# A change to a kernel

A Trainium2 kernel in raw Bass. Each change is traced through the code before it is run; then its result is given, and at the end why.

## The inputs

From the reference program:

~~~python
D_MODEL = 1024
BATCH = 1
SEQ = 256
DEPTH = 1
CONV_WIDTH = D_MODEL
CONV_K = 3
RWKV_HEAD = 64
RWKV_HEADS = D_MODEL // RWKV_HEAD
RWKV_WIDTH = RWKV_HEADS * RWKV_HEAD
DECAY_LORA = 64
AAA_LORA = 64
GATE_LORA = 160
N_EXPERTS = 32
TOP_K = 4
D_FF = D_MODEL
SWIGLU_ALPHA = 1.702
SWIGLU_LIMIT = 7.0
MOE_BLOCK = 256
NORM_EPS = 1e-5
GN_EPS = 64e-5
CONV_COLS = 3 * CONV_WIDTH
RWKV_COLS = 3 * RWKV_WIDTH + DECAY_LORA + AAA_LORA + GATE_LORA
GATE_COLS = 2 * D_MODEL
PROJ_COLS = CONV_COLS + RWKV_COLS + GATE_COLS
kernel_name = "hybrid_conv_rwkv7_moe_block"
_drawn_inputs = setup_inputs
def setup_inputs(seed: int = 0) -> dict:
    key = jax.random.key(seed)
    ks = jax.random.split(key, 24)
    L = DEPTH
    nrm = lambda k, shape, scale: jax.random.normal(k, shape, jnp.float32) * scale
    return {
        "x": nrm(ks[0], (BATCH, SEQ, D_MODEL), 1.0),
        "norm_mix_g": 1.0 + nrm(ks[1], (L, D_MODEL), 0.02),
        "w_in": nrm(ks[2], (L, D_MODEL, PROJ_COLS), D_MODEL ** -0.5),
        "conv_w": nrm(ks[3], (L, CONV_K, CONV_WIDTH), CONV_K ** -0.5),
        "shift_mu": jax.random.uniform(ks[4], (L, RWKV_COLS), jnp.float32),
        "decay_w0": jax.random.uniform(ks[5], (L, RWKV_WIDTH), jnp.float32, minval=-6.0, maxval=-1.0),
        "decay_w2": nrm(ks[6], (L, DECAY_LORA, RWKV_WIDTH), 0.1 * DECAY_LORA ** -0.5),
        "iclr_a0": nrm(ks[7], (L, RWKV_WIDTH), 0.5),
        "iclr_a2": nrm(ks[8], (L, AAA_LORA, RWKV_WIDTH), 0.1 * AAA_LORA ** -0.5),
        "gate_g2": nrm(ks[9], (L, GATE_LORA, RWKV_WIDTH), GATE_LORA ** -0.5),
        "k_k": 0.85 + nrm(ks[10], (L, RWKV_WIDTH), 0.02),
        "k_a": 1.0 + nrm(ks[11], (L, RWKV_WIDTH), 0.02),
        "r_k": nrm(ks[12], (L, RWKV_HEADS, RWKV_HEAD), 0.1),
        "ln_x_g": 1.0 + nrm(ks[13], (L, RWKV_WIDTH), 0.02),
        "ln_x_b": nrm(ks[14], (L, RWKV_WIDTH), 0.01),
        "w_out": nrm(ks[15], (L, D_MODEL, D_MODEL), D_MODEL ** -0.5),
        "norm_ffn_g": 1.0 + nrm(ks[16], (L, D_MODEL), 0.02),
        "router_w": nrm(ks[17], (L, D_MODEL, N_EXPERTS), D_MODEL ** -0.5),
        "router_b": nrm(ks[18], (L, N_EXPERTS), 0.01),
        "exp_w1": nrm(ks[19], (L, N_EXPERTS, D_MODEL, 2 * D_FF), D_MODEL ** -0.5),
        "exp_b1": nrm(ks[20], (L, N_EXPERTS, 2 * D_FF), 0.01),
        "exp_w2": nrm(ks[21], (L, N_EXPERTS, D_FF, D_MODEL), D_FF ** -0.5),
        "exp_b2": nrm(ks[22], (L, N_EXPERTS, D_MODEL), 0.01),
        "norm_final_g": 1.0 + nrm(ks[23], (D_MODEL,), 0.02),
    }
def setup_inputs(seed=0):
    import zlib
    import numpy as np
    out = dict(_drawn_inputs(seed))
    spreads = {}
    factors = {'decay_w2': 8.0,
     'k_k': 3.589,
     'k_a': 4.402,
     'ln_x_g': 3.316,
     'ln_x_b': 5.148,
     'exp_b1': 8.0,
     'exp_b2': 8.0,
     'norm_final_g': 2.9}
    for name, (base, spread) in spreads.items():
        noise = np.random.default_rng([zlib.crc32(name.encode()), seed]).standard_normal(out[name].shape)
        drawn = base * np.exp(spread * noise) if base else spread * noise
        out[name] = __import__('jax').numpy.asarray(drawn.astype(out[name].dtype))
    for name, factor in factors.items():
        out[name] = (out[name] * factor).astype(out[name].dtype)
    return out
~~~

## The kernel

This version passes the check below. Parts that the changes do not touch are left out, as marked.

~~~python
from contextlib import ExitStack
import numpy as np
import concourse.bass as bass
from concourse import mybir
ALU = mybir.AluOpType
ACT = mybir.ActivationFunctionType
F32 = mybir.dt.float32
BF16 = mybir.dt.bfloat16
I32 = mybir.dt.int32
U32 = mybir.dt.uint32
AX_X = mybir.AxisListType.X
P = 128
T = 256
D = 1024
TT = T // P
KT = D // P
HEAD = 64
E = 32
TOP = 4
CAP = 64
NORM_EPS, GN_EPS = 1e-5, 64e-5
ALPHA, LIMIT = 1.702, 7.0
KAPPA = float(np.exp(-0.5))
FAR = 1.0e4
COL_GB, COL_GC, COL_XIN = 0, D, 2 * D
COL_R, COL_K, COL_V = 3 * D, 4 * D, 5 * D
COL_LORA = 6 * D
LORA = 288
COL_GATE_CONV = COL_LORA + LORA
# ... lines 30 to 38 stand in the diff
    _n += _w
NCONST = _n
PARAMS = [("norm_mix_g", 8), ("mu_r", 8), ("mu_k", 8), ("mu_v", 8), ("mu_lora", 3), ("w0", 8), ("a0", 8),
          ("k_k", 8), ("k_a", 8), ("r_k", 8), ("ln_g", 8), ("ln_b", 8), ("conv0", 8), ("conv1", 8), ("conv2", 8)]
P_AT, _n = {}, 0
for _name, _w in PARAMS:
    P_AT[_name] = _n
    _n += _w
NPAR = _n
# ... lines 48 to 63 left out
def build(nc, x, w_in, w_out, norm_ffn_g, norm_final_g, w2, a2, g2, router_w, router_b,
          exp_w1, exp_b1, exp_w2, exp_b2, params, consts, out):
    with ExitStack() as ctx:
        def sb(name, shape, dt=F32):
            return ctx.enter_context(nc.sbuf_tensor(name, shape, dt))
        def sem(name):
            return ctx.enter_context(nc.semaphore(name))
        ring = sb("ring", [P, 16, 2048])
# ... lines 72 to 74 left out
        i_XN, i_CS, i_GC, i_GB, i_SW, i_XI, i_G2, i_TMP, i_BON, i_G = range(10)
        flat = lambda i: work[:, i] if i < 7 else ring[:, 5 + i]
        XN, CS, SW, XI, TMP, BON, G = (arr(flat(i)) for i in (i_XN, i_CS, i_SW, i_XI, i_TMP, i_BON, i_G))
        Y = SW
        N_KEPT = NCONST - 144 - 2 * P
        cst = sb("cst", [P, N_KEPT])
        par = sb("par", [P, NPAR])
        inv = sb("inv", [P, 35])
        col = sb("col", [P, 64])
# ... lines 84 to 88 left out
        left0 = sb("left0", [P, D])
        norm_pick, norm_at = left1[:, 0:144], left1[:, 144:144 + 2 * P]
        zb, ub = left0[:, 0:KT * HEAD], left0[:, KT * HEAD:2 * KT * HEAD]
# ... lines 92 to 94 left out
        dec = sb("dec", [P, KT, NCH - 1])
# ... lines 96 to 102 stand in the diff
        temps = (flat(i_GB), spare, ring[:, 4], ring[:, 5])
        mAT, mA, mA2, mL = ([unit(t, i) for t in temps] for i in range(4))
# ... lines 105 to 113 stand in the diff
        y_squared = sem("y_squared")
        y_var = sem("y_var")
        y_root = sem("y_root")
# ... lines 117 to 123 stand in the diff
        h3_left = sem("h3_left")
        group_in = [sem(f"group_in{i}") for i in range(4)]
        w2_half_in = [sem(f"w2_half_in{i}") for i in range(4)]
# ... lines 127 to 133 stand in the diff
        const_rest = sem("const_rest")
# ... lines 135 to 139 left out
        norm_spread = sem("norm_spread")
# ... lines 141 to 146 left out
        dve_chain = sem("dve_chain")
# ... lines 148 to 154 stand in the diff
        blk_shifted = sem("blk_shifted")
# ... lines 156 to 158 left out
        mu_in = sem("mu_in")
# ... lines 160 to 180 left out
        s_made = sem("s_made")
# ... lines 182 to 190 stand in the diff
        b2_split = sem("b2_split")
        b2_used = sem("b2_used")
# ... lines 193 to 211 stand in the diff
        sig_ready = sem("sig_ready")
# ... lines 213 to 215 left out
        y_ready = sem("y_ready")
# ... lines 217 to 228 left out
        LOADS = [0, 1, 2, 0, 1, 2, 0] + [1, 0] * 5 + [2, 1]
        def chunk(n):
            s = 2 * LOADS[n]
# ... lines 232 to 238 stand in the diff
        kinds = [("shifted", b) for b in range(27)]
# ... lines 240 to 267 left out
        GROUP = [8, 12, 4, 0]
# ... lines 269 to 274 left out
        HB = flat(i_XN).rearrange("p (t d) -> p t d", t=TT)
        HN = flat(i_CS).rearrange("p (t d) -> p t d", t=TT)
        XR = HN
        HNT = arr(flat(i_XI))
# ... lines 279 to 283 left out
        b1s = flat(i_G2)[:, 0:1024].bitcast(BF16)
# ... lines 285 to 289 left out
        actb, actT, yb = (flat(i_SW)[:, 512 * i:512 * i + 512] for i in range(3))
# ... lines 291 to 297 left out
        ge = sb("ge", [P, TT, 8])
        gw = sb("gw", [P, TT, E + 1])
        msk = sb("msk", [P, TT, E], BF16)
        aboveb = flat(i_G2)[:, 1536:1600].bitcast(BF16)
        onesb = flat(i_G2)[:, 1600:1664].bitcast(BF16)
        sel1f = flat(i_G2)[:, 1664:1728]
        gcol = sb("gcol", [P, KT])
        rk = sb("rk", [P, TT, E + 1])
        hot = hots[:].rearrange("p (t e k) -> p t e k", t=TT, k=TOP)
        cnt = sb("cnt", [P, 8])
        rounds = sb("rounds", [P, 1], I32)
        sel = sb("sel", [P, TT, CAP], BF16)
        gsel = gsels[:].rearrange("p (t n) -> p t n", t=TT)
        oh = sb("oh", [3 * E, CAP], BF16)
        block = ctx.enter_context(nc.Block())
        @block.sync
# ... lines 314 to 321 stand in the diff
                    sp.wait_ge(dve_e[3], 11)
                elif n >= 3:
                    sp.wait_ge(blk_done, blocks_until(buffer_before(n)))
                s, _ = chunk_in(n)
                if n < NIN:
                    at = 0
                    for c0, width in stream[n]:
# ... lines 329 to 334 stand in the diff
                                 w_out[0].rearrange("(k p) n -> p k n", p=P)[:, :, c0:c0 + CHUNK]).then_inc(s, 16)
                if n == 1:
                    sp.dma_start(flat(i_GB)[0:64, 0:D], w2[0]).then_inc(lora_in, 16)
                    sp.dma_start(flat(i_GB)[64:128, 0:D], a2[0]).then_inc(lora_in, 16)
                    sp.dma_start(flat(i_GB)[:, D:2 * D], g2[0, 0:P]).then_inc(lora_in, 16)
# ... lines 340 to 350 left out
            def load_w1(e, u, j, half=None):
                src = exp_w1[0, bass.ds(e, 1), j * 4 * P:(j + 1) * 4 * P, :]
                g = group(u, j)
                if half is None:
                    dst = ring[:, GROUP[g]:GROUP[g] + 4, :].rearrange("p s n -> p (s n)")
# ... lines 356 to 361 left out
            def load_w2(e, u, j):
                g = group(u, 2)
                src = exp_w2[0, bass.ds(e, 1), j * 4 * P:(j + 1) * 4 * P, :].rearrange(
                    "a (p s) n -> p (a s n)", s=4)
                dst = ring[:, GROUP[g] + 2 * j:GROUP[g] + 2 * j + 2, :].rearrange("p s n -> p (s n)")
# ... lines 367 to 404 left out
            for t in range(TT):
                sp.wait_ge(out_ready, t + 1)
                sp.dma_start(out[0, t * P:(t + 1) * P, :], HB[:, t, :]).then_inc(out_done, 16)
            sp.wait_ge(out_done, 16 * TT)
# ... lines 409 to 427 stand in the diff
                    kind, m = kinds[b - 2]
# ... lines 429 to 436 left out
            def project(b):
                n, c0, width = blocks[b]
                bank_free(b)
# ... lines 440 to 445 stand in the diff
                last.then_inc(blk_done, 1)
# ... lines 447 to 754 left out
            OUT = ((4, 5), (0, 1))
            def out_product(t, half, k0, n=4):
                s, v = chunk_in(NIN + half)
                pe.wait_ge(s, v)
                for k in range(k0, k0 + n):
                    if t + half == 0:
                        pe.wait_ge(conv_added, k + 1)
# ... lines 762 to 781 stand in the diff
                return last
# ... lines 783 to 802 stand in the diff
            pe.wait_ge(sel_ready, 1)
            for k in range(KT):
# ... lines 805 to 816 stand in the diff
                        for s in range(3):
                            last = mm(ps[6][:, k * CAP:(k + 1) * CAP], H3[:, t, s, every_fourth(k)],
                                      sel[:, t, :], start=t + s == 0, stop=t + s == 3)
# ... lines 820 to 852 stand in the diff
# ... lines 853 to 855 left out
                    for part in range(2):
# ... lines 857 to 868 left out
                    last = nc.tensor.transpose(ps[4][:, c * P:(c + 1) * P], actb[:, every_fourth(c)], C("ident"))
# ... lines 870 to 872 left out
                    last = nc.tensor.transpose(ps[7][:, t * P:(t + 1) * P], gsel[:, t, :], C("ident"))
# ... lines 874 to 880 left out
                for j in range(4):
# ... lines 882 to 885 left out
                    for i in range(2):
                        k = 2 * j + i
                        lhs = actT[:, (k % 4) * P + (k // 4) * CAP:(k % 4) * P + (k // 4) * CAP + CAP]
                        for half in range(2):
                            last = mm(ps[7][64 * half:64 * half + 64, :], lhs,
# ... lines 891 to 896 stand in the diff
                with pe.Fori(0, E // 4) as i:
                    for u in range(4):
                        expert(r, i, u)
            pe.wait_ge(y_ready, n_rounds * E + 1)
            for t in range(TT):
                for half in range(2):
                    last = mm(ps[2 * t + half][:, :], gts[64 * half:64 * half + 64, t * P:(t + 1) * P],
                              yb[64 * half:64 * half + 64, :], start=False, stop=False, skip_group_check=True)
                last.then_inc(last_sum, 1)
# ... lines 906 to 911 stand in the diff
                act.wait_ge(x_in[t], 16)
                af(flat(i_SW)[:, 0:D], flat(i_G2)[:, t * D:(t + 1) * D], ACT.Square,
                   accum_out=col[:, t:t + 1]).then_inc(act_rms, 1)
# ... lines 915 to 928 stand in the diff
                if bias is None:
                    af(o, src, ACT.Copy).then_inc(lora_copied, 1)
                else:
                    af(o, src, ACT.Sigmoid, bias=bias).then_inc(lora_copied, 1)
# ... lines 933 to 938 left out
            act.dma_start(gcol[:], norm_ffn_g[0].rearrange("(k p) -> p k", p=P),
                          allow_slow_non_contiguous=True).then_inc(late_in, 16)
# ... lines 941 to 1007 left out
            def turned(c, i, dst):
                act.wait_ge(pe_f[c], 4 + i)
                af(dst[:, :, toks(c)], by_m(ps[BANK_B[c]][:, :]), ACT.Copy).then_inc(act_f[c], 1)
# ... lines 1011 to 1106 left out
            act.dma_start(gffn, norm_ffn_g[0:1, :].partition_broadcast(P)).then_inc(gffn_in, 16)
# ... lines 1108 to 1112 left out
            take_gc(6)
# ... lines 1114 to 1149 stand in the diff
            part(2, 1)
            act.wait_ge(h3_cast, 6)
            act.dma_start(gfin, norm_final_g.partition_broadcast(P)).then_inc(gfin_in, 16)
            act.wait_ge(rounds_in, 1)
            n_rounds = act.value_load(rounds[0:1, 0:1], min_val=1, max_val=4)
            with act.Fori(0, n_rounds) as r:
                with act.Fori(0, E) as e:
                    it = r * E + e
                    act.wait_ge(glu_ready, it + 1)
                    af(sig, glu, ACT.Sigmoid, scale=ALPHA).then_inc(sig_ready, 1)
                    act.wait_ge(gathered, it + 2)
                    af(xe, ps[6][:, :], ACT.Copy).then_inc(xe_ready, 1)
# ... lines 1162 to 1169 stand in the diff
            ptt, pcp = nc.gpsimd.tensor_tensor, nc.gpsimd.tensor_copy
            by_m = lambda t: t.rearrange("p (m n) -> p m n", m=KT)
            def first_e(c):
                pool.wait_ge(dve_e[c], 1)
# ... lines 1174 to 1180 stand in the diff
            pool.wait_ge(b1_split, 1)
            ptt(b1f[0:nb, :], b1f[0:nb, :], b1s[0:nb, :], ALU.subtract).then_inc(b1_split, 1)
# ... lines 1183 to 1185 left out
            pcp(b1s[E:2 * E, :], b1m[E:2 * E, :]).then_inc(b1_split, 1)
# ... lines 1187 to 1222 left out
            def left(t, s_):
                pool.wait_ge(h3_cast, 3 * t + s_ + 1)
                ptt(h3tmp[t], HN[:, t, :] if s_ == 0 else h3tmp[t], H3[:, t, s_, :], ALU.subtract).then_inc(h3_left, 1)
            left(0, 0)
            left(0, 1)
            pool.wait_ge(wout_done, 2 * TT)
            nc.gpsimd.memset(yb, 0.0).then_inc(y_ready, 1)
            nc.gpsimd.memset(gts, 0.0).then_inc(gt_ready, 1)
# ... lines 1231 to 1239 stand in the diff
            linked = [0]
            def link(ins):
                linked[0] += 1
                ins.then_inc(dve_chain, 1)
                v.wait_ge(dve_chain, linked[0])
            def per_feature(name, n=T):
                return par[:, P_AT[name]:P_AT[name] + KT].unsqueeze(2).to_broadcast([P, KT, n])
            def root_mean(src, dst, signal):
                ts(col[:, dst:dst + 2], col[:, src:src + 2], 1.0 / D, NORM_EPS, ALU.mult, ALU.add).then_inc(signal, 1)
            nc.vector.memset(col[:, 30:31], NORM_EPS)
            link(nc.vector.memset(col[:, 31:32], GN_EPS))
            v.wait_ge(act_rms, 2)
# ... lines 1252 to 1263 stand in the diff
            for i, n in enumerate(("mu_k", "mu_r", "mu_v", "k_a")):
                link(ts(inv[:, 3 + 8 * i:11 + 8 * i], par[:, P_AT[n]:P_AT[n] + 8], -1.0, 1.0, ALU.mult, ALU.add))
            v.sem_inc(dve_rms, 1)
# ... lines 1267 to 1296 left out
            v.sem_inc(dve_step, 1)
            shift(12)
            v.wait_ge(norm_root, 1)
            nc.vector.reciprocal(nrm, nrm).then_inc(norm_inv, 1)
            shift(13)
            v.wait_ge(factor_made, KT)
# ... lines 1303 to 1309 stand in the diff
                    last = tt(KK[:, m, :], KK[:, m, :], ps[4 + g][:, T * i:T * i + T], ALU.mult)
            link(last)
            v.sem_inc(dve_step, 1)
# ... lines 1313 to 1549 left out
            gate_in(7)
# ... lines 1551 to 1564 stand in the diff
            v.wait_ge(gffn_in, 16)
            v.wait_ge(b2_split, 6)
# ... lines 1567 to 1600 stand in the diff
            def pick_gates(e):
                for t in range(TT):
                    ts(gsel[:, t, :], C("slot"), rk[:, t, bass.ds(e, 1)], gw[:, t, bass.ds(e, 1)],
                       ALU.is_equal, ALU.mult).then_inc(gsel_ready, 1)
# ... lines 1605 to 1612 stand in the diff
                link(stt(cnt[:, 5:6], cnt[:, 4:5], float(n * CAP), cnt[:, 5:6], ALU.is_gt, ALU.add))
# ... lines 1614 to 1620 stand in the diff
            for t in range(TT):
# ... lines 1622 to 1629 stand in the diff
                    it = r * E + e
                    v.wait_ge(gathered, it + 1)
                    pick_rows(e + 1)
                    v.wait_ge(w_used, it * 12 + 24)
                    ts(glu, ps[4][:, :], LIMIT, None, ALU.min).then_inc(glu_ready, 1)
                    ts(lin, ps[5][:, :], LIMIT, -LIMIT, ALU.min, ALU.max).then_inc(u_free, 1)
# ... lines 1636 to 1645 left out
                    v.wait_ge(b2_used, it + 1)
                    pick_bias(e + 1)
                    v.wait_ge(w_used, it * 12 + 28)
                    cp(yb, ps[7][:, :]).then_inc(y_ready, 1)
                v.wait_ge(sel_ready, (r + 1) * E + 1)
                v.wait_ge(gsel_ready, (r + 1) * (2 * E) + 2)
# ... lines 1652 to 1671 stand in the diff
# ... lines 1672 to 1679 left out
    parts = [one("norm_mix_g"), mu[0:D], mu[D:2 * D], mu[2 * D:3 * D], lora, one("decay_w0"), one("iclr_a0"),
# ... lines 1681 to 1689 left out
~~~

## The check

Each version is built for the chip and then run in the instruction-level simulator with its race detector on. The run must end, and the outputs must be finite and agree with the reference within bounds. A version can fail by a data race, a semaphore race, a deadlock, NaN or inf, wrong values, a read of memory that it has not written, or a refusal by the build. The simulator fills memory that was never written with NaN and refuses most reads of bytes that still belong to an earlier tile.

## Change 1, to the kernel above

~~~diff
--- before.py
+++ after.py
@@ -30,9 +30,10 @@
 COL_GATE_RWKV = COL_GATE_CONV + D
 CHUNK = 512
 NCH = T // HEAD
-CONSTS = [("ident", P), ("above", P), ("head_ones", P), ("ones", P), ("slot", P), ("expert", E), ("pick", E),
+CONSTS = [("ident", P), ("above", P), ("head_ones", P), ("ones", P), ("slot", P), ("expert", E),
           ("ident64", 64), ("above64", 64), ("above_eq64", 64), ("centre64", 64), ("below8", 64), ("above8", 64),
-          ("pair8", 64), ("pair16", 64), ("pair32", 64), ("norm_pick", 144), ("norm_spread", 2 * P)]
+          ("pair8", 64), ("pair16", 64), ("pair32", 64), ("pick", E + 8),
+          ("norm_pick", 144), ("norm_spread", 2 * P)]
 C_AT, _n = {}, 0
 for _name, _w in CONSTS:
     C_AT[_name] = _n
@@ -96,7 +97,9 @@
         gn = sb("gn", [P, 2, 4, KT])
         C = lambda n, w=P: cst[:, C_AT[n]:C_AT[n] + w]
         pc = lambda n, m, h=P: par[0:h, P_AT[n] + m:P_AT[n] + m + 1]
-        ps = [ctx.enter_context(nc.psum_tensor(f"ps{i}", [P, 512], F32)) for i in range(8)]
+        sums = [ctx.enter_context(nc.psum_tensor(f"sums{t}", [P, D], F32)) for t in range(TT)]
+        ps = [sums[i // 2][:, 512 * (i % 2):512 * (i % 2) + 512] for i in range(4)]
+        ps += [ctx.enter_context(nc.psum_tensor(f"ps{i}", [P, 512], F32)) for i in range(4, 8)]
         UNIT = KT * HEAD
         unit = lambda t, i: t[:, i * UNIT:(i + 1) * UNIT]
         mE, mAK, mRK, mRB = ([unit(t, c) for c in range(NCH)] for t in (ring[:, 11], flat(i_CS), flat(i_TMP), flat(i_GC)))
@@ -105,9 +108,10 @@
         mS, mP, mPT = mAT, mA, mA2
         yt = [unit(flat(i_GB), i) for i in range(2)]
         sq = left1[:, 0:UNIT]
+        ones_row, scale_diag = left0[:, 0:P], left0[:, P:P + T]
         gffn, gfin = flat(i_GB)[:, 1024:2048], flat(i_CS)[:, 0:1024]
         HG = (flat(i_CS)[:, 1024:2048], flat(i_GB)[:, 0:1024])
-        const_in = sem("const_in")
+        par_in = sem("par_in")
         x_in = [sem(f"x_in{t}") for t in range(TT)]
         b1_in = sem("b1_in")
         factors_ready = sem("factors_ready")
@@ -117,7 +121,7 @@
         y_normed = sem("y_normed")
         y_turned = sem("y_turned")
         lora_in = sem("lora_in")
-        slot_in = [sem(f"slot_in{i}") for i in range(12)]
+        slot_in = [sem(f"slot_in{i}") for i in range(3)]
         xres_in = sem("xres_in")
         late_in = sem("late_in")
         h3_cast = sem("h3_cast")
@@ -127,7 +131,6 @@
         gfin_in = sem("gfin_in")
         half_in = {(1, 0): sem("second_half_in"), (1, 1): sem("refill_half_in"), (3, 1): sem("last_half_in")}
         last_sum = sem("last_sum")
-        scaled_on_pool = sem("scaled_on_pool")
         merged = sem("merged")
         y_gated = sem("y_gated")
         hs_copied = sem("hs_copied")
@@ -148,7 +151,9 @@
         act_chain = sem("act_chain")
         act_rms = sem("act_rms")
         dve_rms = sem("dve_rms")
-        xt_ready = sem("xt_ready")
+        ident_in = sem("ident_in")
+        xt_weighted = sem("xt_weighted")
+        ones_made = sem("ones_made")
         xn_ready = sem("xn_ready")
         blk_done = sem("blk_done")
         blk_scaled = sem("blk_scaled")
@@ -182,9 +187,18 @@
         s_taken = sem("s_taken")
         wout_done = sem("wout_done")
         xt_done = sem("xt_done")
-        dve_h = sem("dve_h")
-        act_h = sem("act_h")
-        pe_h = sem("pe_h")
+        rows_added = sem("rows_added")
+        rows_turned = sem("rows_turned")
+        rows_rooted = sem("rows_rooted")
+        half_squares = sem("half_squares")
+        bias_made = sem("bias_made")
+        hn_made = sem("hn_made")
+        hn_weighted = sem("hn_weighted")
+        inv_made = sem("inv_made")
+        routed = sem("routed")
+        ranked = sem("ranked")
+        gaps_made = sem("gaps_made")
+        gates_made = sem("gates_made")
         rounds_in = sem("rounds_in")
         b2_in = sem("b2_in")
         b1_split = sem("b1_split")
@@ -193,19 +207,21 @@
         oh_ready = sem("oh_ready")
         gsel_ready = sem("gsel_ready")
         outs_zeroed = sem("outs_zeroed")
+        outs_seeded = sem("outs_seeded")
+        half_scaled = sem("half_scaled")
+        rows_summed = sem("rows_summed")
         sel1f_ready = sem("sel1f_ready")
         rw_ready = sem("rw_ready")
         gffn_in = sem("gffn_in")
         bf_consts = sem("bf_consts")
-        hnt_half = sem("hnt_half")
+        hnt_dve = sem("hnt_dve")
+        hnt_act = sem("hnt_act")
         sel_ready = sem("sel_ready")
         gathered = sem("gathered")
         gate_turned = sem("gate_turned")
         xe_ready = sem("xe_ready")
-        mask0 = sem("mask0")
-        rank0 = sem("rank0")
+        mask_made = sem("mask_made")
         gt_ready = sem("gt_ready")
-        b1_used = sem("b1_used")
         w_used = sem("w_used")
         u_free = sem("u_free")
         glu_ready = sem("glu_ready")
@@ -232,7 +248,7 @@
             return ring[:, s:s + 2, :].rearrange("p s c -> p (s c)").rearrange("p (k c) -> p k c", k=KT)
         def chunk_in(n):
             parts = [len(stream[i]) if i < NIN else 1 for i in range(n + 1) if LOADS[i] == LOADS[n]]
-            return slot_in[2 * LOADS[n]], 16 * sum(parts)
+            return slot_in[LOADS[n]], 16 * sum(parts)
         def buffer_before(n):
             return max(i for i in range(n) if LOADS[i] == LOADS[n])
         blocks = [(0, 0, P), (0, P, P), (0, 2 * P, 32)]
@@ -314,8 +330,6 @@
         def _(sp):
             for t in range(TT):
                 sp.dma_start(flat(i_G2)[:, t * D:(t + 1) * D], x[0, t * P:(t + 1) * P, :]).then_inc(x_in[t], 16)
-            sp.dma_start(cst[:, 0:P], consts[:, 0:P]).then_inc(const_in, 16)
-            sp.dma_start(par[:], params).then_inc(const_in, 16)
             for n in range(NIN + 2):
                 if n == NIN:
                     sp.wait_ge(dve_e[2], 11)
@@ -329,6 +343,11 @@
                         sp.dma_start(chunk(n)[:, :, at:at + width],
                                      w_in[0].rearrange("(k p) n -> p k n", p=P)[:, :, c0:c0 + width]).then_inc(s, 16)
                         at += width
+                    if n == 0:
+                        mu_tail = P_AT["mu_lora"] + 2
+                        for g in range(4):
+                            sp.dma_start(col[32 * g:32 * g + 32, 40:41], params[0:32, mu_tail:mu_tail + 1],
+                                         allow_slow_non_contiguous=True).then_inc(mu_in, 16)
                 else:
                     c0 = (n - NIN) * CHUNK
                     sp.dma_start(chunk(n)[:, :, :],
@@ -409,19 +428,24 @@
         @block.tensor
         def _(pe):
             mm = nc.tensor.matmul
-            pe.wait_ge(const_in, 32)
-            pe.wait_ge(xt_ready, 2)
-            xs = ring[:, 11]
-            for k in range(KT):
-                if k >= 4:
-                    pe.wait_ge(xn_ready, k - 3)
-                for t in range(TT):
-                    last = nc.tensor.transpose(ps[k % 4][:, t * P:(t + 1) * P],
-                                               xs[:, t * D + k * P:t * D + (k + 1) * P], C("ident"))
-                last.then_inc(xt_done, 1)
+            def turned(j):
+                return ps[j][:, 0:T] if j < 7 else ps[6][:, T:2 * T]
+            pe.wait_ge(ident_in, 16)
+            for t in range(TT):
+                pe.wait_ge(x_in[t], 16)
+                for k in range(KT):
+                    last = nc.tensor.transpose(turned(k)[:, t * P:(t + 1) * P],
+                                               flat(i_G2)[:, t * D + k * P:t * D + (k + 1) * P], C("ident"))
+                    if t == 1:
+                        last.then_inc(xt_done, 1)
+            pe.wait_ge(ones_made, 1)
+            for t in range(TT):
+                pe.wait_ge(dve_rms, t + 2)
+                last = mm(ps[7][:, t * P:(t + 1) * P], ones_row, scale_diag[:, t * P:(t + 1) * P], start=True, stop=True)
+            last.then_inc(norm_spread, 1)
             def bank_free(b):
                 if b < 4:
-                    pe.wait_ge(xn_ready, KT)
+                    pe.wait_ge(xt_weighted, b + 1)
                 elif b < N_FIRST:
                     pe.wait_ge(blk_shifted, b - 3)
                 else:
@@ -440,6 +464,8 @@
                 s, v = chunk_in(n)
                 pe.wait_ge(s, v)
                 for k in range(KT):
+                    if b == 0:
+                        pe.wait_ge(xn_ready, k + 1)
                     for g in range(4 if width == 32 else 1):
                         last = mm(bank_of(b)[width * g:width * g + width, 0:T], chunk(n)[:, k, c0:c0 + width], XN[:, k, :],
                                   start=k == 0, stop=k == KT - 1)
@@ -762,20 +788,19 @@
                     last = mm(ps[OUT[t][half]][:, :], Y[:, k, t * P:(t + 1) * P], chunk(NIN + half)[:, k, :],
                               start=k == 0, stop=k == KT - 1)
                 return last
-            def turn_hb(t):
-                pe.wait_ge(dve_h, (1, 3)[t])
+            def turn_hb(t, half):
+                pe.wait_ge(rows_added, 2 * t + half + 1)
                 if t == 0:
                     pe.wait_ge(y_gated, NCH)
-                for k in range(KT):
-                    last = nc.tensor.transpose(ps[(2, 6)[t] + k // 4][:, (k % 4) * P:(k % 4) * P + P],
+                for k in range(4 * half, 4 * half + 4):
+                    last = nc.tensor.transpose(ps[(2, 6)[t] + half][:, (k % 4) * P:(k % 4) * P + P],
                                                HB[:, t, k * P:(k + 1) * P], C("ident"))
-                    if k % 4 == 3:
-                        last.then_inc(pe_h, 1)
+                last.then_inc(rows_turned, 1)
             def route(t, half):
-                if half == 0:
-                    pe.wait_ge(hnt_half, t + 1)
+                if t == half:
+                    pe.wait_ge(hnt_dve, t + 1)
                 else:
-                    pe.wait_ge(act_h, 2 + 2 * t)
+                    pe.wait_ge(hnt_act, t + 1)
                 for k in range(4 * half, 4 * half + 4):
                     last = mm(ps[4 + t][:, 0:E], HNT[:, k, t * P:(t + 1) * P], rw[:, k, :],
                               start=k == 0, stop=k == KT - 1)
@@ -783,20 +808,23 @@
             out_product(0, 0, 0, 8).then_inc(wout_done, 1)
             out_product(0, 1, 0, 8).then_inc(wout_done, 1)
             out_product(1, 0, 0, 8).then_inc(wout_done, 1)
-            turn_hb(0)
-            out_product(1, 1, 0, 4)
+            turn_hb(0, 0)
+            turn_hb(0, 1)
+            out_product(1, 1, 0, 2)
             pe.wait_ge(rw_ready, 1)
             route(0, 0)
-            route(0, 1).then_inc(pe_h, 1)
-            out_product(1, 1, 4, 4).then_inc(wout_done, 1)
+            route(0, 1).then_inc(routed, 1)
+            out_product(1, 1, 2, 5)
             pe.wait_ge(bf_consts, 2)
-            pe.wait_ge(mask0, 1)
-            mm(ps[4][:, E:2 * E], aboveb, msk[:, 0, :], start=True, stop=True).then_inc(rank0, 1)
+            pe.wait_ge(mask_made, 1)
+            mm(ps[4][:, E:2 * E], aboveb, msk[:, 0, :], start=True, stop=True).then_inc(ranked, 1)
+            out_product(1, 1, 7, 1).then_inc(wout_done, 1)
             pe.wait_ge(wout_done, 2 * TT)
             pe.sem_inc(w_used, 8)
-            turn_hb(1)
+            turn_hb(1, 0)
+            turn_hb(1, 1)
             route(1, 0)
-            route(1, 1).then_inc(pe_h, 1)
+            route(1, 1).then_inc(routed, 1)
             def every_fourth(k):
                 return slice(4 * P * (k // 4) + k % 4, 4 * P * (k // 4 + 1), 4)
             pe.wait_ge(h3_cast, 3)
@@ -805,12 +833,26 @@
                 for s in range(3):
                     mm(ps[6][:, k * CAP:(k + 1) * CAP], H3[:, 0, s, every_fourth(k)], sel[:, 0, :],
                        start=k + s == 0, stop=False, skip_group_check=True)
-            pe.wait_ge(act_h, 4)
-            pe.wait_ge(dve_h, 5)
+            def first_bias(count):
+                pe.wait_ge(oh_ready, count)
+                for part in range(2):
+                    for half in range(2):
+                        mm(ps[4 + part][64 * half:64 * half + 64, :], oh[:, :],
+                           b1s[0:3 * E, part * D + half * 512:part * D + half * 512 + 512],
+                           start=True, stop=False)
+            pe.wait_ge(u_free, 1)
+            first_bias(1)
+            pe.wait_ge(mask_made, 2)
             mm(ps[7][:, E:2 * E], onesb, msk[:, 0, :], start=True, stop=False)
             mm(ps[7][:, E:2 * E], aboveb, msk[:, 1, :], start=False, stop=True)
             mm(ps[7][:, 2 * E:3 * E], onesb, msk[:, 0, :], start=True, stop=False)
-            mm(ps[7][:, 2 * E:3 * E], onesb, msk[:, 1, :], start=False, stop=True).then_inc(pe_h, 1)
+            mm(ps[7][:, 2 * E:3 * E], onesb, msk[:, 1, :], start=False, stop=True).then_inc(ranked, 1)
+            pe.wait_ge(y_ready, 1)
+            pe.wait_ge(gt_ready, 1)
+            zeros = yb.bitcast(BF16)
+            for i in range(4):
+                last = mm(ps[i][:, :], zeros[:, 0:P], zeros[:, 0:512], start=True, stop=True)
+            last.then_inc(outs_zeroed, 1)
             def gather():
                 for k in range(KT):
                     for t in range(TT):
@@ -820,33 +862,21 @@
                 last.then_inc(gathered, 1)
             def combine(count):
                 pe.wait_ge(y_ready, count)
+                pe.wait_ge(outs_seeded, 2 * TT)
                 for t in range(TT):
                     for half in range(2):
                         last = mm(ps[2 * t + half][:, :], gts[64 * half:64 * half + 64, t * P:(t + 1) * P],
                                   yb[64 * half:64 * half + 64, :], start=False, stop=False, skip_group_check=True)
                 last.then_inc(combined, 1)
             pe.wait_ge(sel1f_ready, 1)
+            pe.wait_ge(hn_made, 2)
             for k in range(KT):
                 last = mm(ps[6][:, k * CAP:(k + 1) * CAP], HN[:, 1, every_fourth(k)], sel1f, start=False, stop=k == KT - 1,
                           skip_group_check=True)
             last.then_inc(gathered, 1)
-            pe.wait_ge(y_ready, 1)
-            pe.wait_ge(gt_ready, 1)
-            zeros = yb.bitcast(BF16)
-            for i in range(4):
-                last = mm(ps[i][:, :], zeros[:, 0:P], zeros[:, 0:512], start=True, stop=True)
-            last.then_inc(outs_zeroed, 1)
             def expert(r, i, u):
                 it = r * E + i * 4 + u
                 turn_no = r * (E // 4) + i
-                pe.wait_ge(u_free, it + 1)
-                pe.wait_ge(oh_ready, it + 1)
-                for part in range(2):
-                    for half in range(2):
-                        last = mm(ps[4 + part][64 * half:64 * half + 64, :], oh[:, :],
-                                  b1s[0:3 * E, part * D + half * 512:part * D + half * 512 + 512],
-                                  start=True, stop=False)
-                last.then_inc(b1_used, 1)
                 pe.wait_ge(xe_ready, it + 1)
                 for k in range(8):
                     if k % 4 == 2 and (u, k // 4) in half_in:
@@ -891,6 +921,8 @@
                                       ring[:, slot(u, 8 + j), i * D + half * 512:i * D + half * 512 + 512],
                                       start=False, stop=k == 7)
                     last.then_inc(w_used, 1)
+                pe.wait_ge(u_free, it + 2)
+                first_bias(it + 2)
             pe.wait_ge(rounds_in, 1)
             n_rounds = pe.value_load(rounds[0:1, 0:1], min_val=1, max_val=4)
             with pe.Fori(0, n_rounds) as r:
@@ -906,6 +938,8 @@
         @block.scalar
         def _(act):
             af = nc.scalar.activation
+            act.dma_start(cst[:, 0:P], consts[:, 0:P]).then_inc(ident_in, 16)
+            act.dma_start(par[:], params).then_inc(par_in, 16)
             act.wait_ge(dve_chain, 1)
             af(gn[:, 0, 0, 0:1], col[:, 31:32], ACT.Sqrt)
             for t in range(TT):
@@ -915,14 +949,12 @@
                 act.wait_ge(act_rms, t + 1)
             act.wait_ge(dve_rms, 1)
             af(col[:, 4:6], col[:, 2:4], ACT.Sqrt).then_inc(act_rms, 1)
-            mu_tail = P_AT["mu_lora"] + 2
-            for g in range(4):
-                act.dma_start(col[32 * g:32 * g + 32, 40:41], params[0:32, mu_tail:mu_tail + 1],
-                              allow_slow_non_contiguous=True).then_inc(mu_in, 16)
+            act.wait_ge(par_in, 16)
             for k in range(KT):
-                act.wait_ge(xt_done, k + 1)
-                af(XN[:, k, :], ps[k % 4][:, 0:T], ACT.Copy, scale=pc("norm_mix_g", k)).then_inc(xn_ready, 1)
-            act.wait_ge(dve_rms, 3)
+                act.wait_ge(xt_done, k + 1 if k < 6 else KT)
+                src = ps[k][:, 0:T] if k < 7 else ps[6][:, T:2 * T]
+                af(XN[:, k, :], src, ACT.Copy, scale=pc("norm_mix_g", k)).then_inc(xt_weighted, 1)
+            act.wait_ge(dve_rms, 4)
             def take_lora(i, dst, bias=None):
                 act.wait_ge(lora_done, i + 1)
                 o, src = dst[:, i // 2 % KT if i < 2 * KT else i % KT, :], ps[4 + i % 4][:, 0:T]
@@ -1114,36 +1146,42 @@
             take_gc(7)
             gate_conv(6)
             gate_conv(7)
-            def root_of_squares(t, src, dst, squared, ready, n, signal):
-                act.wait_ge(ready, n)
-                af(squared[:, t, :], HB[:, t, :], ACT.Square, accum_out=col[:, src + t:src + t + 1]).then_inc(act_chain, 1)
-                squares[0] += 1
-                act.wait_ge(act_chain, squares[0])
-                af(col[:, dst + t:dst + t + 1], col[:, src + t:src + t + 1], ACT.Sqrt, scale=1.0 / D,
-                   bias=col[:, 30:31]).then_inc(signal, 1)
-            squares = [0]
             GC_rows = flat(i_GC).rearrange("p (t d) -> p t d", t=TT)
             def part(s_, t):
                 if s_ == 0:
-                    act.wait_ge(dve_h, 2 + 2 * t)
+                    act.wait_ge(hn_made, t + 1)
                 else:
                     act.wait_ge(h3_left, 2 * t + s_)
                 af(H3[:, t, s_, :], HN[:, t, :] if s_ == 0 else h3tmp[t], ACT.Copy).then_inc(h3_cast, 1)
-            def take_hb(t):
-                act.wait_ge(pe_h, 3 * t + 2)
-                af(HNT[:, 4:8, t * P:(t + 1) * P],
-                   ps[(2, 6)[t] + 1][:, :].rearrange("p (k n) -> p k n", k=4), ACT.Copy).then_inc(act_h, 1)
+            def take_hb(t, half):
+                act.wait_ge(rows_turned, 2 * t + half + 1)
+                af(HNT[:, 4 * half:4 * half + 4, t * P:(t + 1) * P],
+                   ps[(2, 6)[t] + half][:, :].rearrange("p (k n) -> p k n", k=4), ACT.Copy).then_inc(hnt_act, 1)
+            def square_half(half):
+                act.wait_ge(rows_added, 3 + half)
+                af(flat(i_GC)[:, 1536:2048], HB[:, 1, 512 * half:512 * half + 512], ACT.Square,
+                   accum_out=col[:, 32 + half:33 + half]).then_inc(half_squares, 1)
             act.wait_ge(b2_split, 6)
-            root_of_squares(0, 8, 12, HN, dve_h, 1, act_h)
-            take_hb(0)
+            act.wait_ge(rows_added, 2)
+            af(HN[:, 0, :], HB[:, 0, :], ACT.Square, accum_out=col[:, 8:9]).then_inc(act_chain, 1)
+            act.wait_ge(act_chain, 1)
+            af(col[:, 12:13], col[:, 8:9], ACT.Sqrt, scale=1.0 / D, bias=col[:, 30:31]).then_inc(rows_rooted, 1)
+            take_hb(0, 1)
             part(0, 0)
+            square_half(0)
             part(1, 0)
-            root_of_squares(1, 8, 12, HN, dve_h, 3, act_h)
-            take_hb(1)
             part(2, 0)
+            take_hb(1, 0)
+            square_half(1)
+            act.wait_ge(half_squares, 2)
+            act.wait_ge(bias_made, 1)
+            af(col[:, 13:14], col[:, 33:34], ACT.Sqrt, scale=1.0 / D, bias=col[:, 34:35]).then_inc(rows_rooted, 1)
+            act.wait_ge(hn_weighted, 2)
+            act.wait_ge(inv_made, 1)
+            af(HN[:, 1, :], HN[:, 1, :], ACT.Copy, scale=col[:, 15:16]).then_inc(hn_made, 1)
             part(0, 1)
-            act.wait_ge(dve_h, 6)
-            af(ge[:, :, 0:TOP], ge[:, :, 0:TOP], ACT.Exp).then_inc(act_h, 1)
+            act.wait_ge(gaps_made, 1)
+            af(ge[:, :, 0:TOP], ge[:, :, 0:TOP], ACT.Exp).then_inc(gates_made, 1)
             act.wait_ge(gathered, 1)
             af(xe, ps[6][:, :], ACT.Copy).then_inc(xe_ready, 1)
             part(1, 1)
@@ -1162,8 +1200,21 @@
                     act.wait_ge(act_turned, it + 1)
                     af(actT, ps[4][:, :], ACT.Copy).then_inc(at_ready, 1)
             af(gn[:, 0, 0, 0:1], col[:, 31:32], ACT.Sqrt)
-            for t in range(TT):
-                root_of_squares(t, 16, 20, GC_rows, dve_h, 8 + t, act_h)
+            def square_half(t, half):
+                act.wait_ge(last_sum, t + 1)
+                if not half:
+                    act.wait_ge(half_scaled, 2 * t + 1)
+                af(GC_rows[:, t, 512 * half:512 * half + 512], ps[2 * t + half], ACT.Square,
+                   accum_out=col[:, 32 + 2 * t + half:33 + 2 * t + half]).then_inc(half_squares, 1)
+            def root_rows(t):
+                act.wait_ge(rows_summed, t + 1)
+                af(col[:, 20 + t:21 + t], col[:, 36 + t:37 + t], ACT.Sqrt, scale=1.0 / D, bias=col[:, 30:31]).then_inc(rows_rooted, 1)
+            square_half(0, 1)
+            square_half(0, 0)
+            square_half(1, 1)
+            root_rows(0)
+            square_half(1, 0)
+            root_rows(1)
         @block.gpsimd
         def _(pool):
             nb = 3 * E
@@ -1174,7 +1225,9 @@
                 ptt(by_m(mE[c]), by_m(mAT[c]), C("ident64", 64).unsqueeze(1).to_broadcast([P, KT, HEAD]),
                     ALU.add).then_inc(e1_made[c], 1)
             per_feature = lambda name: par[:, P_AT[name]:P_AT[name] + KT].unsqueeze(2).to_broadcast([P, KT, T])
-            pool.wait_ge(xt_ready, 2)
+            nc.gpsimd.memset(ones_row, 1.0).then_inc(ones_made, 1)
+            pool.wait_ge(xt_done, KT)
+            pool.wait_ge(act_rms, 2)
             pool.wait_ge(const_rest, 32)
             pool.wait_ge(b1_in, 48)
             pcp(b1s[0:nb, :], b1f[0:nb, :]).then_inc(b1_split, 1)
@@ -1231,9 +1284,6 @@
             pool.wait_ge(sel1f_ready, 1)
             left(1, 0)
             left(1, 1)
-            pool.wait_ge(dve_h, 9)
-            pool.wait_ge(gfin_in, 16)
-            ptt(HG[1], HB[:, 1, :], gfin, ALU.mult).then_inc(scaled_on_pool, 1)
         @block.vector
         def _(v):
             tt, ts, stt, cp = nc.vector.tensor_tensor, nc.vector.tensor_scalar, nc.vector.scalar_tensor_tensor, nc.vector.tensor_copy
@@ -1252,12 +1302,14 @@
             root_mean(0, 2, dve_rms)
             v.wait_ge(act_rms, 3)
             link(nc.vector.reciprocal(col[:, 6:8], col[:, 4:6]))
+            v.wait_ge(ident_in, 16)
             for t in range(TT):
-                last = ts(ring[:, 11, t * D:(t + 1) * D], flat(i_G2)[:, t * D:(t + 1) * D], col[:, 6 + t:7 + t], None, ALU.mult)
-                last.then_inc(xt_ready, 1)
-            v.wait_ge(xt_ready, 2)
-            v.sem_inc(dve_rms, 1)
-            v.wait_ge(const_in, 32)
+                ts(scale_diag[:, t * P:(t + 1) * P], C("ident"), col[:, 6 + t:7 + t], None, ALU.mult).then_inc(dve_rms, 1)
+            v.wait_ge(norm_spread, 1)
+            for k in range(KT):
+                v.wait_ge(xt_weighted, k + 1)
+                tt(XN[:, k, :], XN[:, k, :], ps[7][:, 0:T], ALU.mult).then_inc(xn_ready, 1)
+            v.wait_ge(par_in, 16)
             link(ts(inv[:, 0:2], par[:, P_AT["mu_lora"]:P_AT["mu_lora"] + 2], -1.0, 1.0, ALU.mult, ALU.add))
             v.wait_ge(mu_in, 64)
             link(ts(inv[:, 2:3], col[:, 40:41], -1.0, 1.0, ALU.mult, ALU.add))
@@ -1303,7 +1355,7 @@
             v.wait_ge(key_made, KT)
             link(tt(Kt, Kt, G, ALU.mult))
             shift(14)
-            v.wait_ge(norm_spread, 1)
+            v.wait_ge(norm_spread, 2)
             for i in range(2):
                 for g in range(4):
                     m = 4 * i + g
@@ -1551,14 +1603,16 @@
             gate_conv(7)
             add_conv(7)
             def choose(t):
-                v.wait_ge(pe_h, 3 * t + 3)
+                v.wait_ge(routed, t + 1)
                 link(stt(lg[:, t, :], ps[4 + t][:, 0:E], col[:, 14 + t:15 + t], rb, ALU.mult, ALU.add))
+                if t:
+                    v.sem_inc(u_free, 1)
                 link(nc.vector.max(mx[:, t, :], lg[:, t, :]))
                 link(nc.vector.max_index(mi[:, t, :], mx[:, t, :], lg[:, t, :]))
                 link(cp(mif[:, t, :], mi[:, t, :]))
                 link(tt(hot[:, t], C("expert", E).unsqueeze(2).to_broadcast([P, E, TOP]),
                         mif[:, t, 0:TOP].unsqueeze(1).to_broadcast([P, E, TOP]), ALU.is_equal))
-                link(nc.vector.tensor_reduce(msk[:, t, :], hot[:, t], AX_X, ALU.max))
+                nc.vector.tensor_reduce(msk[:, t, :], hot[:, t], AX_X, ALU.max).then_inc(mask_made, 1)
             OUT = ((4, 5), (0, 1))
             v.wait_ge(xres_in, 16 * TT)
             v.wait_ge(late_in, 16 * 3)
@@ -1567,34 +1621,45 @@
             def add_rows(t, half):
                 s_ = slice(512 * half, 512 * half + 512)
                 v.wait_ge(wout_done, 2 * t + half + 1)
-                return tt(HB[:, t, s_], XR[:, t, s_], ps[OUT[t][half]][:, :], ALU.add)
-            def norm_rows(t):
-                v.wait_ge(pe_h, 3 * t + 1)
-                cp(HNT[:, 0:4, t * P:(t + 1) * P],
-                   ps[(2, 6)[t]][:, :].rearrange("p (k n) -> p k n", k=4)).then_inc(hnt_half, 1)
-                v.wait_ge(act_h, 1 + 2 * t)
-                link(nc.vector.reciprocal(col[:, 14 + t:15 + t], col[:, 12 + t:13 + t]))
-                stt(HN[:, t, :], HB[:, t, :], col[:, 14 + t:15 + t], gffn, ALU.mult, ALU.mult).then_inc(dve_h, 1)
+                tt(HB[:, t, s_], XR[:, t, s_], ps[OUT[t][half]][:, :], ALU.add).then_inc(rows_added, 1)
+            def take_hb(t, half):
+                v.wait_ge(rows_turned, 2 * t + half + 1)
+                cp(HNT[:, 4 * half:4 * half + 4, t * P:(t + 1) * P],
+                   ps[(2, 6)[t] + half][:, :].rearrange("p (k n) -> p k n", k=4)).then_inc(hnt_dve, 1)
+            def weigh(half):
+                s_ = slice(512 * half, 512 * half + 512)
+                v.wait_ge(rows_added, 3 + half)
+                tt(HN[:, 1, s_], HB[:, 1, s_], gffn[:, s_], ALU.mult).then_inc(hn_weighted, 1)
+            def rank(t, bank):
+                v.wait_ge(mask_made, t + 1)
+                link(ts(rk[:, t, 0:E], msk[:, t, :], -FAR, FAR, ALU.mult, ALU.add))
+                v.wait_ge(ranked, t + 1)
+                link(tt(rk[:, t, 0:E], rk[:, t, 0:E], ps[bank][:, E:2 * E], ALU.add))
             add_rows(0, 0)
-            add_rows(0, 1).then_inc(dve_h, 1)
-            norm_rows(0)
+            add_rows(0, 1)
+            take_hb(0, 0)
+            v.wait_ge(rows_rooted, 1)
+            link(nc.vector.reciprocal(col[:, 14:15], col[:, 12:13]))
+            stt(HN[:, 0, :], HB[:, 0, :], col[:, 14:15], gffn, ALU.mult, ALU.mult).then_inc(hn_made, 1)
             add_rows(1, 0)
+            weigh(0)
+            v.wait_ge(half_squares, 1)
+            ts(col[:, 34:35], col[:, 32:33], 1.0 / D, NORM_EPS, ALU.mult, ALU.add).then_inc(bias_made, 1)
             choose(0)
-            v.sem_inc(mask0, 1)
-            add_rows(1, 1).then_inc(dve_h, 1)
-            link(ts(rk[:, 0, 0:E], msk[:, 0, :], -FAR, FAR, ALU.mult, ALU.add))
-            v.wait_ge(rank0, 1)
-            link(tt(rk[:, 0, 0:E], rk[:, 0, 0:E], ps[4][:, E:2 * E], ALU.add))
+            rank(0, 4)
             ts(sel[:, 0, :], C("slot", CAP), rk[:, 0, 0:1], None, ALU.is_equal).then_inc(sel_ready, 1)
-            norm_rows(1)
+            ts(oh[:], C("ones", CAP)[0:3 * E], cst[0:3 * E, C_AT["pick"]:C_AT["pick"] + 1], None, ALU.mult).then_inc(oh_ready, 1)
+            add_rows(1, 1)
+            take_hb(1, 1)
+            weigh(1)
+            v.wait_ge(rows_rooted, 2)
+            nc.vector.reciprocal(col[:, 15:16], col[:, 13:14]).then_inc(inv_made, 1)
+            v.wait_ge(inv_made, 1)
             choose(1)
-            v.sem_inc(dve_h, 1)
-            v.sem_inc(u_free, 1)
+            rank(1, 7)
+            ts(sel1f, C("slot", CAP), rk[:, 1, 0:1], None, ALU.is_equal).then_inc(sel1f_ready, 1)
             link(tt(ge[:, :, 0:TOP], mx[:, :, 0:TOP], mx[:, :, 0:1].to_broadcast([P, TT, TOP]), ALU.subtract))
-            v.sem_inc(dve_h, 1)
-            link(ts(rk[:, 1, 0:E], msk[:, 1, :], -FAR, FAR, ALU.mult, ALU.add))
-            v.wait_ge(pe_h, 7)
-            link(tt(rk[:, 1, 0:E], rk[:, 1, 0:E], ps[7][:, E:2 * E], ALU.add))
+            v.sem_inc(gaps_made, 1)
             def pick_rows(e):
                 tt(sel[:], C("slot", CAP).unsqueeze(1).to_broadcast([P, TT, CAP]),
                    rk[:, :, bass.ds(e, 1)].to_broadcast([P, TT, CAP]), ALU.is_equal).then_inc(sel_ready, 1)
@@ -1605,8 +1670,6 @@
             def pick_bias(e):
                 ts(oh[:], C("ones", CAP)[0:3 * E], cst[0:3 * E, bass.ds(e + C_AT["pick"], 1)], None,
                    ALU.mult).then_inc(oh_ready, 1)
-            ts(sel1f, C("slot", CAP), rk[:, 1, 0:1], None, ALU.is_equal).then_inc(sel1f_ready, 1)
-            pick_bias(0)
             link(nc.vector.tensor_reduce(cnt[:, 4:5], ps[7][:, 2 * E:3 * E], AX_X, ALU.max))
             link(ts(cnt[:, 5:6], cnt[:, 4:5], float(CAP), 1.0, ALU.is_gt, ALU.add))
             for n in range(2, T // CAP):
@@ -1614,7 +1677,7 @@
             link(cp(rounds[:], cnt[:, 5:6]))
             v.sem_inc(rounds_in, 1)
             link(ts(rk[:, :, E:E + 1], rk[:, :, 0:1], -float(CAP), None, ALU.add))
-            v.wait_ge(act_h, 5)
+            v.wait_ge(gates_made, 1)
             link(nc.vector.tensor_reduce(cnt[:, 0:TT], ge[:, :, 0:TOP], AX_X, ALU.add))
             link(nc.vector.reciprocal(cnt[:, 2:2 + TT], cnt[:, 0:TT]))
             link(tt(ge[:, :, 0:TOP], ge[:, :, 0:TOP], cnt[:, 2:2 + TT].unsqueeze(2).to_broadcast([P, TT, TOP]), ALU.mult))
@@ -1622,8 +1685,11 @@
                 link(tt(hot[:, t], hot[:, t], ge[:, t, 0:TOP].unsqueeze(1).to_broadcast([P, E, TOP]), ALU.mult))
             link(nc.vector.tensor_reduce(gw[:, :, 0:E], hot, AX_X, ALU.add))
             link(cp(gw[:, :, E:E + 1], gw[:, :, 0:1]))
-            v.sem_inc(dve_h, 1)
             pick_gates(0)
+            v.wait_ge(outs_zeroed, 1)
+            for t in range(TT):
+                for half in range(2):
+                    cp(ps[2 * t + half], HB[:, t, 512 * half:512 * half + 512]).then_inc(outs_seeded, 1)
             n_rounds = v.value_load(rounds[0:1, 0:1], min_val=1, max_val=4)
             with v.Fori(0, n_rounds) as r:
                 with v.Fori(0, E) as e:
@@ -1652,20 +1718,28 @@
                 ts(rk[:], rk[:], -float(CAP), None, ALU.add).then_inc(round_ready, 1)
                 v.wait_ge(round_ready, r + 1)
             v.wait_ge(gfin_in, 16)
-            for t in range(TT):
+            def scale_half(t, half):
+                s_ = slice(512 * half, 512 * half + 512)
                 v.wait_ge(last_sum, t + 1)
-                for half in range(2):
-                    s_ = slice(512 * half, 512 * half + 512)
-                    last = tt(HB[:, t, s_], HB[:, t, s_], ps[2 * t + half][:, :], ALU.add)
-                last.then_inc(dve_h, 1)
-            v.wait_ge(dve_h, 8)
-            link(tt(HG[0], HB[:, 0, :], gfin, ALU.mult))
-            for t in range(TT):
-                v.wait_ge(act_h, 6 + t)
+                if half:
+                    v.wait_ge(half_squares, 2 * t + 3)
+                tt(HG[t][:, s_], ps[2 * t + half], gfin[:, s_], ALU.mult).then_inc(half_scaled, 1)
+            def scale_rows(t):
+                v.wait_ge(rows_rooted, TT + t + 1)
                 link(nc.vector.reciprocal(col[:, 22 + t:23 + t], col[:, 20 + t:21 + t]))
-                if t:
-                    v.wait_ge(scaled_on_pool, 1)
+                v.wait_ge(half_scaled, 2 * t + 2)
                 ts(HB[:, t, :], HG[t], col[:, 22 + t:23 + t], None, ALU.mult).then_inc(out_ready, 1)
+            def sum_row(t):
+                v.wait_ge(half_squares, 2 * t + 4)
+                tt(col[:, 36 + t:37 + t], col[:, 32 + 2 * t:33 + 2 * t], col[:, 33 + 2 * t:34 + 2 * t], ALU.add).then_inc(rows_summed, 1)
+            scale_half(0, 0)
+            scale_half(0, 1)
+            sum_row(0)
+            scale_half(1, 0)
+            scale_rows(0)
+            scale_half(1, 1)
+            sum_row(1)
+            scale_rows(1)
 _DIRECT = ["x", "w_in", "w_out", "norm_ffn_g", "norm_final_g", "decay_w2", "iclr_a2", "gate_g2", "router_w",
            "router_b", "exp_w1", "exp_b1", "exp_w2", "exp_b2"]
 def kernel(**inputs):
~~~

### Trace

1. Hunks in order.
   - `CONSTS`: `pick` moves before `norm_pick` and widens to `E + 8`.
   - `ps[0..3]` become halves of `sums[0..1]`.
   - `ones_row` and `scale_diag` take `left0[:, 0:384]`.
   - Semaphores are renamed or split; `slot_in` has 3.
   - SP: the mu tail loads move here. ACT: `ident` and `par` loads move there.
   - PE start: raw x is transposed into banks 0..6, then a matmul spreads the scale into bank 7. ACT weights XN and DVE multiplies it by bank 7.
   - PE tail: routing, masks, `first_bias`, and zeroing move. ACT and DVE split the row norms by halves.
   - DVE seeds banks 0..3 with HB. The final norm reads PSUM. Pool loses its last multiply.

2. Constants. `N_KEPT = NCONST - 144 - 2 * P` still ends just before `norm_pick`, because `pick` is the last kept entry. `cst` grows 32 bytes per partition. `pick_bias(e + 1)` at e=31 reads column 32 of `pick`, now inside its own padding. How the host fills the padding is left out. It affects only expert 0 of a later round.

3. PSUM layout. `[P, D]` F32 is 4 KiB, two banks, so two such tensors plus four single banks make eight. Each `ps[i]`, i<4, is exactly one bank wide, and no matmul output crosses 512 columns. Legal.

4. `slot_in[LOADS[n]]`: LOADS holds only 0, 1 and 2, so three semaphores suffice with the same counts as indices 0, 2 and 4 had. The semaphore total rises by three (19 removed, 22 added). The Trainium skill's architecture overview gives 256 per core; the kernel's full total is partly left out.

5. Start of PE. It waits `ident_in` 16 and `x_in[t]`. For t=0 it writes eight column blocks, and for t=1 increments `xt_done` 1..8. k=7 shares bank 6 with k=6. Could ACT read bank 6 while PE writes it? ACT waits `k + 1 if k < 6 else KT`, so k=6 and k=7 wait for 8. For k=0 it reads bank 0 after the t=1 write to it. No collision.

6. Scale. `dve_rms` is 1 after `root_mean`, then 2 and 3 from the two `scale_diag` writes. PE waits 2, then 3. `col[:, 6:8]` is linked before use and `ident_in` is awaited. The matmul of ones against diag(scale) gives scale_j on every partition, which is the value wanted for XN's token columns. Bank 7 is not used by the transposes. DVE waits `norm_spread` 1, and the later waiter now asks 2, matching one added increment. The closing `sem_inc` makes `dve_rms` 4, which ACT waits for.

7. XN. ACT writes it and increments `xt_weighted` k+1; DVE waits that, multiplies in place with one PSUM operand, and increments `xn_ready`. PE in block 0 waits `xn_ready` k+1, and blocks 0..3 wait `xt_weighted` b+1 for their bank. Is bank 7 or 4..6 reused too soon? Any later PE product follows block 0, which has seen `xn_ready` 8, hence all reads of banks 4..7. Closed.

8. x lives in `flat(i_G2)`, which Pool overwrites with `b1s`. Readers are now ACT's squares and PE's transposes. Pool waits `xt_done` 8 and `act_rms` 2, so both are covered. `left0[:, 0:384]` is written by Pool and DVE before PE reads it; does anything else occupy `left0` then? The visible tenants `zb` and `ub` belong to the later state phase. Other aliases are in left-out lines and stay open.

9. `par` is read by ACT after `par_in` and by DVE after `par_in`. The mu tail is read after `mu_in` 64, still four DMAs of 16.

10. Rows. `rows_added` goes 1..4 in the order (0,0),(0,1),(1,0),(1,1). `rows_turned` follows the same order. DVE takes (0,0) and (1,1); ACT takes (0,1) and (1,0). `route` with t==half waits `hnt_dve` t+1, otherwise `hnt_act` t+1. All four pairings agree. `out_product(1,1)` covers k 0..1, 2..6, 7.

11. HN aliases XR. `weigh(0)` overwrites row 1 half 0 after `rows_added` 3, when only the other half is still needed by `add_rows(1,1)`. `weigh(1)` waits 4. ACT's full square writes row 0 after 2. Safe.

12. Both mid-phase squares write junk to `flat(i_GC)[:, 1536:2048]`. Is the second write ordered behind the first? ACT waits `rows_added` 4, and DVE reaches that add only after its `half_squares` 1 wait. Ordered. Other tenants of that strip are not fully printed. `col` 34 is D⁻¹·col32+eps, and the root adds col33/D: the right mean. Reciprocal, `inv_made`, then ACT's in-place scaling gives `hn_made` 2. Both of its inputs are awaited.

13. Cycle check: PE waits `mask_made` 1 before the last k. DVE needs `half_squares` 1, which needs `rows_added` 3 and ACT's `part(0, 0)`, needing `hn_made` 1, already made. No part depends on `wout_done` 4.

14. `first_bias(1)` writes banks 4 and 5 after `u_free` 1. That increment follows the linked read of bank 5, and DVE's bank 4 rank read is linked earlier. `oh_ready` 1 is set before. In the loop, `u_free` reaches it+2 at the `lin` read and `oh_ready` it+2 after `pick_bias(e + 1)`. At it=0 both are 2, at 15 both 17, at 31 both 33: no hang. `oh` is overwritten only after `b2_used` it+1, and in the next trip that count follows `first_bias` in PE order. Bank 4's transposed data is consumed through `actT` before the w2 products.

15. Mask matmuls in bank 7: the second `start=True` clears bits, not data, and the first group is finished. DVE reads both after `ranked` 2.

16. Seeding. The skill's PSUM page warns that VectorE writes leave the bits alone, and a nonzero seed is lost where they are clear. Here zero matmuls with `start=True` over all 128 partitions and 512 columns set every bit; `outs_zeroed` precedes the copies and `outs_seeded` 4 precedes `combine`, whose matmuls have start=False. The residual is therefore accumulated onto. PE zeroes before `gathered`, and DVE's wait sits after `pick_gates(0)`, so there is no cycle: PE needs Pool's `y_ready` and `gt_ready` and earlier DVE and ACT work, none of it behind `outs_zeroed`.

17. Final. `half_squares` starts at 2 and reaches 3 for (0,1), 4 for (0,0), 5 for (1,1), 6 for (1,0). DVE scales bank 0 while ACT squares bank 1, then they swap through `half_scaled` 1 and `half_squares` 3. For t=1, banks 2 and 3 swap through 3 and 5. `sum_row` waits 4 and 6. `rows_rooted` 3 and 4 match `TT + t + 1`. ACT's `root_rows(0)` precedes the square that needs `half_scaled` 3, already given before `scale_rows(0)`. HG[0] overwrites HN row 1 only after all gathers. No collision and no cycle.

18. Weighing. No printed line yields a fault. The riskiest new access is the nonzero seed in banks 0..3, closed by `v.wait_ge(outs_zeroed, 1)` after full-bank `start=True` matmuls, and `pe.wait_ge(outs_seeded, 2 * TT)`. What remains is unseen aliases of `left0` and the GC strip. The forecast is a pass.

Verdict before the run: it passes the check (chance of passing: 83 in 100).

### Result

The version passed the check. It also gave the right result on a Trainium2 chip.

## Why change 1 passed

A near version failed with a data race:

~~~text
PsumBankConflict: PSUM bank conflict (core 0): Activation READ(ps6) and the earlier PE WRITE(ps6) both use PSUM bank 6, partitions 0-31, and nothing orders them: the earlier instruction is PE instruction #16 and engine Activation is only synchronized with PE instructions through #15.
Prior Instruction I-560 :  PE Matmult out=[dt.float32@ps6_set+384:[[512, 128], [1, 128]]] in=[dt.float32@cst_set:[[1288, 128], [1, 128]], dt.float32@work_set+14208:[[14336, 128], [1, 128]]] start_tensor_calc=True stop_tensor_calc=True is_transpose=True tile_size=(128, 128) tile_position=(0, 0)  update:S[xt_done]++1
[cut]
~~~

From that version to this one:

~~~diff
--- before.py
+++ after.py
@@ -952,5 +952,5 @@
             act.wait_ge(par_in, 16)
             for k in range(KT):
-                act.wait_ge(xt_done, k + 1)
+                act.wait_ge(xt_done, k + 1 if k < 6 else KT)
                 src = ps[k][:, 0:T] if k < 7 else ps[6][:, T:2 * T]
                 af(XN[:, k, :], src, ACT.Copy, scale=pc("norm_mix_g", k)).then_inc(xt_weighted, 1)
~~~

The start-up could most easily have broken on bank 6, which holds two of the eight transposed blocks: `turned(6)` is `ps[6][:, 0:T]` and `turned(7)` is `ps[6][:, T:2 * T]`. PE runs k=7 straight after k=6 and raises `xt_done` once per k at t=1. With a plain `k + 1`, ACT would read block 6 at count 7, while the t=1 transpose of block 7 may still be writing columns 384 to 511 of that bank.

The near version did this. Its message names PE's write at `ps6_set+384`, with `update:S[xt_done]++1`, against an Activation read synchronized only through the previous PE instruction. That write is k=7, t=1.

The line `act.wait_ge(xt_done, k + 1 if k < 6 else KT)` makes k=6 and k=7 wait for 8, so every transpose has finished. Blocks 0 to 5 each have a bank to themselves, so `k + 1` is enough there.

The deciding rule is the PSUM page's: guard by bank and quadrant, not by address, since two engines in one bank and quadrant collide even at disjoint columns. The message applies it to bank 6, partitions 0-31.

The seed also holds: full-bank `start=True` matmuls set the bits, and `outs_zeroed` and `outs_seeded` order the copies.

The trace in hindsight. The forecast was right. Step 5 decided it: it asked whether ACT could read bank 6 while PE writes it, and closed that with the wait for 8. Step 18 ranked the seed in banks 0..3 as the riskiest access, while the near version failed on bank 6. Steps 2, 8 and 12 rested on left-out lines. The passing run and the right chip result settle the `left0` and GC strip doubts for these inputs. They do not show whether a second round ran, so the `pick` padding for its expert 0 stays open.

To carry over. When transposes or products are packed two to a PSUM bank and quadrant and another engine drains them one by one, check that each drain waits for the last write into that bank and quadrant, not only for its own columns, or that the later write waits for the drain.
